# A change to a kernel

A Trainium2 kernel in Tile. Each change is traced through the code before it is run; then its result is given, and at the end why.

## The reference

~~~python
import jax, jax.numpy as jnp
from jax import lax
import numpy as np
D_MODEL = 1024
BATCH = 1
SEQ = 1024
DEPTH = 1
HEAD_DIM = 64
W_CONV = D_MODEL // 2
W_ATTN = D_MODEL - W_CONV
N_CONV_GROUPS = W_CONV // HEAD_DIM
N_ATTN_HEADS = W_ATTN // HEAD_DIM
CONV_K = 3
D_FF = 4 * D_MODEL
PLE_DIM = 256
Q_BLOCK = 128
EPS = 1e-6
IN_COLS = 3 * W_CONV + 3 * W_ATTN
kernel_name = "hymba_shortconv_stickbreaking_hybrid"
def rmsnorm(x, g):
    xf = x.astype(jnp.float32)
    y = xf * lax.rsqrt(jnp.mean(xf * xf, axis=-1, keepdims=True) + EPS)
    return (y * g.astype(jnp.float32)).astype(x.dtype)
def head_rmsnorm(y, g):
    b, s, w = y.shape
    yf = y.astype(jnp.float32).reshape(b, s, w // HEAD_DIM, HEAD_DIM)
    yf = yf * lax.rsqrt(jnp.mean(yf * yf, axis=-1, keepdims=True) + EPS)
    return (yf.reshape(b, s, w) * g.astype(jnp.float32)).astype(y.dtype)
def short_gated_conv(b_gate, c_gate, u, w_conv):
    v = c_gate * u
    y = lax.conv_general_dilated(
        v, w_conv[:, None, :].astype(v.dtype),
        window_strides=(1,), padding=[(CONV_K - 1, 0)],
        dimension_numbers=('NWC', 'WIO', 'NWC'),
        feature_group_count=v.shape[-1])
    return b_gate * y
def stick_breaking_attention(q, k, v):
    b, h, s, dh = q.shape
    n_blk = s // Q_BLOCK
    scale = dh ** -0.5
    qb = q.reshape(b, h, n_blk, Q_BLOCK, dh).transpose(2, 0, 1, 3, 4)
    kf = k.astype(jnp.float32)
    vf = v.astype(jnp.float32)
    key_pos = jnp.arange(s)
    def one_block(args):
        qi, blk = args
        z = jnp.einsum('bhqd,bhkd->bhqk', qi.astype(jnp.float32), kf) * scale
        q_pos = blk * Q_BLOCK + jnp.arange(Q_BLOCK)
        mask = key_pos[None, :] < q_pos[:, None]
        log_keep = jnp.where(mask, jax.nn.log_sigmoid(-z), 0.0)
        suffix = lax.cumsum(log_keep, axis=3, reverse=True) - log_keep
        a = jnp.where(mask, jnp.exp(jax.nn.log_sigmoid(z) + suffix), 0.0)
        return jnp.einsum('bhqk,bhkd->bhqd', a, vf)
    out = lax.map(one_block, (qb, jnp.arange(n_blk)))
    return out.transpose(1, 2, 0, 3, 4).reshape(b, h, s, dh).astype(q.dtype)
def setup_inputs(seed: int = 0) -> dict:
    key = jax.random.key(seed)
    ks = jax.random.split(key, 20)
    f32 = jnp.float32
    def nrm(k, shape, fan_in):
        return jax.random.normal(k, shape, f32) * (fan_in ** -0.5)
    def gain(k, shape):
        return 1.0 + 0.02 * jax.random.normal(k, shape, f32)
    return {
        "x": jax.random.normal(ks[0], (BATCH, SEQ, D_MODEL), f32),
        "p": jax.random.normal(ks[1], (DEPTH, BATCH, SEQ, PLE_DIM), f32),
        "g_mix": gain(ks[2], (DEPTH, D_MODEL)),
        "w_in": nrm(ks[3], (DEPTH, D_MODEL, IN_COLS), D_MODEL),
        "conv_w": nrm(ks[4], (DEPTH, CONV_K, W_CONV), CONV_K),
        "g_conv_out": gain(ks[5], (DEPTH, W_CONV)),
        "g_attn_out": gain(ks[6], (DEPTH, W_ATTN)),
        "w_out": nrm(ks[7], (DEPTH, W_CONV + W_ATTN, D_MODEL), W_CONV + W_ATTN),
        "g_mlp": gain(ks[8], (DEPTH, D_MODEL)),
        "w_up": nrm(ks[9], (DEPTH, D_MODEL, D_FF), D_MODEL),
        "w_down": nrm(ks[10], (DEPTH, D_FF, D_MODEL), D_FF),
        "g_ple": gain(ks[11], (DEPTH, D_MODEL)),
        "w_ple_gate": nrm(ks[12], (DEPTH, D_MODEL, D_MODEL), D_MODEL),
        "w_ple_proj": nrm(ks[13], (DEPTH, PLE_DIM, D_MODEL), PLE_DIM),
        "g_final": gain(ks[14], (D_MODEL,)),
    }
def reference(x, p, g_mix, w_in, conv_w, g_conv_out, g_attn_out, w_out, g_mlp, w_up, w_down,
              g_ple, w_ple_gate, w_ple_proj, g_final):
    b, s, _ = x.shape
    splits = [W_CONV, 2 * W_CONV, 3 * W_CONV, 3 * W_CONV + W_ATTN, 3 * W_CONV + 2 * W_ATTN]
    h = x
    for i in range(DEPTH):
        a = rmsnorm(h, g_mix[i])
        proj = a @ w_in[i]
        cb, cc, cu, q, k, v = jnp.split(proj, splits, axis=-1)
        conv_out = head_rmsnorm(short_gated_conv(cb, cc, cu, conv_w[i]), g_conv_out[i])
        to_heads = lambda t: t.reshape(b, s, N_ATTN_HEADS, HEAD_DIM).transpose(0, 2, 1, 3)
        attn = stick_breaking_attention(to_heads(q), to_heads(k), to_heads(v))
        attn = head_rmsnorm(attn.transpose(0, 2, 1, 3).reshape(b, s, W_ATTN), g_attn_out[i])
        h = h + jnp.concatenate([conv_out, attn], axis=-1) @ w_out[i]
        m = rmsnorm(h, g_mlp[i])
        h = h + jnp.square(jax.nn.relu(m @ w_up[i])) @ w_down[i]
        gate = jax.nn.sigmoid(rmsnorm(h, g_ple[i]) @ w_ple_gate[i])
        h = h + gate * (p[i] @ w_ple_proj[i])
    return rmsnorm(h, g_final)
_first_inputs = setup_inputs
def setup_inputs(seed=0):
    import zlib
    import numpy as np
    out = dict(_first_inputs(seed))
    spreads = {}
    factors = {'g_conv_out': 5.269, 'g_attn_out': 5.317, 'g_mlp': 4.081, 'g_ple': 8.0, 'g_final': 2.88}
    for name, (base, spread) in spreads.items():
        noise = np.random.default_rng([zlib.crc32(name.encode()), seed]).standard_normal(out[name].shape)
        drawn = base * np.exp(spread * noise) if base else spread * noise
        out[name] = __import__('jax').numpy.asarray(drawn.astype(out[name].dtype))
    for name, factor in factors.items():
        out[name] = (out[name] * factor).astype(out[name].dtype)
    return out
_narrow_inputs = setup_inputs
def setup_inputs(seed=0):
    out = dict(_narrow_inputs(seed))
    wider = {'g_conv_out': 3.87, 'g_attn_out': 3.86, 'g_ple': 12.0, 'g_final': 3.25}
    for name, times in wider.items():
        mean = out[name].mean()
        out[name] = (mean + times * (out[name] - mean)).astype(out[name].dtype)
    return out
_drawn_inputs = setup_inputs
def setup_inputs(seed=0):
    import zlib
    import numpy as np
    out = dict(_drawn_inputs(seed))
    spreads = {}
    factors = {}
    for name, (base, spread) in spreads.items():
        noise = np.random.default_rng([zlib.crc32(name.encode()), seed]).standard_normal(out[name].shape)
        drawn = base * np.exp(spread * noise) if base else spread * noise
        out[name] = __import__('jax').numpy.asarray(drawn.astype(out[name].dtype))
    for name, factor in factors.items():
        out[name] = (out[name] * factor).astype(out[name].dtype)
    return out
~~~

## The kernel

This version passes the check below.

~~~python
from collections import deque
from contextlib import ExitStack
import concourse.bass as bass
import concourse.tile as tile
from concourse import mybir
from concourse.masks import make_identity
from concourse._compat import with_exitstack
F32 = mybir.dt.float32
F32R = mybir.dt.float32r
AF = mybir.ActivationFunctionType
ALU = mybir.AluOpType
P = 128
S = 1024
D = 1024
KT = D // P
HB = 512
NH = S // HB
EPS = 1e-6
AHEAD = 1
def MULT_DVE(s0, n):
    return True
class Units:
    def __init__(self, pool, sizes):
        self.pool = pool
        self.free_q = {}
        self.n = 0
        self.count = 0
        for g, k in sizes.items():
            self.free_q[g] = deque(range(self.n, self.n + k))
            self.n += k
    def get(self, group, dtype, shape=(P, S)):
        i = self.free_q[group].popleft()
        self.count += 1
        t = self.pool.tile(list(shape), dtype, name=f"u{self.count}", tag=f"u{i}")
        return (t, i, group)
    def put(self, u, group=None):
        self.free_q[group or u[2]].append(u[1])
    def move(self, src, dst, k):
        for _ in range(k):
            self.free_q[dst].append(self.free_q[src].popleft())
def f32(ap):
    return ap.bitcast(F32)
@with_exitstack
def hybrid_layer_kernel(ctx: ExitStack, tc: tile.TileContext, x, p, g_mix, w_in, conv_w, g_conv_out,
                        g_attn_out, w_out, g_mlp, w_up, w_down, g_ple, w_ple_gate, w_ple_proj,
                        g_final, out):
    nc = tc.nc
    x, p, w_in, conv_w, w_out, w_up, w_down, w_gate, w_proj, out = (
        x[0], p[0, 0], w_in[0], conv_w[0], w_out[0], w_up[0], w_down[0], w_ple_gate[0], w_ple_proj[0], out[0])
    const = ctx.enter_context(tc.tile_pool(name="const", bufs=1))
    small = ctx.enter_context(tc.tile_pool(name="small", bufs=4))
    upool = ctx.enter_context(tc.tile_pool(name="units", bufs=1))
    psum = ctx.enter_context(tc.tile_pool(name="psum", bufs=1, space=bass.MemoryType.PSUM))
    dpool = ctx.enter_context(tc.tile_pool(name="dram", bufs=1, space=bass.MemoryType.DRAM))
    U = Units(upool, {"A": 16, "VY": 10, "QK": 9, "T": 8, "W": 5, "C": 2})
    PS_BUFS = {"mm": 2, "z": 2, "tr": 2, "av": 2}
    def bank(tag):
        return psum.tile([P, HB], F32, name="ps_" + tag, tag=tag, bufs=PS_BUFS[tag])
    ident = const.tile([P, P], F32, name="ident")
    make_identity(nc, ident)
    headmean = const.tile([P, 2], F32, name="headmean")
    nc.vector.memset(headmean, 0.0)
    nc.vector.memset(headmean[0:64, 0:1], 1.0 / 64)
    nc.vector.memset(headmean[64:128, 1:2], 1.0 / 64)
    future = const.tile([P, HB], F32, name="future")
    nc.vector.memset(future, 0.0)
    nc.vector.memset(future[:, HB - P:HB], 1.0)
    nc.gpsimd.affine_select(out=future[:, HB - P:HB], in_=future[:, HB - P:HB], pattern=[[1, P]],
                            compare_op=ALU.is_ge, fill=0.0, base=0, channel_multiplier=-1)
    mhalf = const.tile([P, 16], F32, name="mhalf")
    nc.vector.memset(mhalf, -0.5)
    G_MIX, G_MLP, G_PLE, G_CONV, G_ATTN, CW = 0, 8, 16, 24, 28, 32
    gc = const.tile([P, 44], F32, name="gc")
    def load_gains():
        rows_u = U.get("C", F32, (P, S))
        rows = rows_u[0][0:44, 0:P]
        nc.sync.dma_start(out=rows[0:8], in_=g_mix[0].rearrange("(k p) -> k p", p=P))
        nc.sync.dma_start(out=rows[8:16], in_=g_mlp[0].rearrange("(k p) -> k p", p=P))
        nc.sync.dma_start(out=rows[16:24], in_=g_ple[0].rearrange("(k p) -> k p", p=P))
        nc.sync.dma_start(out=rows[24:28], in_=g_conv_out[0].rearrange("(k p) -> k p", p=P))
        nc.sync.dma_start(out=rows[28:32], in_=g_attn_out[0].rearrange("(k p) -> k p", p=P))
        nc.sync.dma_start(out=rows[32:44], in_=conv_w.rearrange("c (k p) -> (c k) p", p=P))
        gt = bank("tr")
        nc.tensor.transpose(gt[:, 0:44], rows, ident[0:44, 0:44])
        nc.vector.tensor_copy(out=gc, in_=gt[:, 0:44])
        U.put(rows_u)
    def split(raw, hi, lo):
        nc.scalar.copy(out=hi, in_=raw)
        nc.vector.tensor_tensor(out=lo, in0=raw, in1=f32(hi), op=ALU.subtract)
    def rstd_of(src, junk):
        ms = small.tile([P, 1], F32, name="ms")
        nc.scalar.activation(junk, src, AF.Square, accum_out=ms)
        me = small.tile([P, 1], F32, name="me")
        nc.gpsimd.tensor_scalar(out=me, in0=ms, scalar1=1.0 / D, scalar2=EPS, op0=ALU.mult, op1=ALU.add)
        rs = small.tile([P, 1], F32, name="rs")
        nc.gpsimd.tensor_tensor(out=rs, in0=me, in1=mhalf[:, 0:1], op=ALU.pow)
        return rs
    def norm_rows(src, dst):
        rs = rstd_of(src, dst)
        nc.vector.tensor_scalar(out=dst, in0=src, scalar1=rs, scalar2=None, op0=ALU.mult)
    def transposed(rows, gcol, hi, lo):
        for d in range(KT):
            tp = bank("tr")
            for i in range(4):
                nc.tensor.transpose(tp[:, i * P:(i + 1) * P], rows[i][:, d * P:(d + 1) * P], ident)
            h = hi[d // 2][:, d % 2, :]
            g = gc[:, gcol + d:gcol + d + 1]
            nc.scalar.activation(h, tp, AF.Copy, scale=g)
            nc.vector.scalar_tensor_tensor(out=lo[d // 2][:, d % 2, :], in0=tp, scalar=g, in1=f32(h),
                                           op0=ALU.mult, op1=ALU.subtract)
    def act_units(group):
        hi = [U.get(group, F32R, (P, 2, HB)) for _ in range(4)]
        lo = [U.get(group, F32R, (P, 2, HB)) for _ in range(4)]
        return hi, lo
    def tiles(us):
        return [u[0] for u in us]
    def product(ps, ops):
        n = 3 * len(ops)
        i = 0
        for (lh, ll, rh, rl) in ops:
            for a, b in ((lh, rh), (lh, rl), (ll, rh)):
                nc.tensor.matmul(ps, a, b, start=(i == 0), stop=(i == n - 1))
                i += 1
    pp_d = dpool.tile([S, D], F32, name="pp_d")
    def ple_projection():
        wr = U.get("W", F32, (P, S))
        wr2 = U.get("W", F32, (P, S))
        pin = [U.get("T", F32, (P, 4, 256)) for _ in range(2)]
        for h in range(2):
            nc.sync.dma_start(out=pin[h][0], in_=p[h * HB:(h + 1) * HB].rearrange("(t p) e -> p t e", p=P))
        nc.scalar.dma_start(out=wr[0], in_=w_proj[0:P])
        nc.scalar.dma_start(out=wr2[0], in_=w_proj[P:2 * P])
        load_gains()
        wph, wpl = [], []
        for r in (wr, wr2):
            a, b = U.get("W", F32R), U.get("W" if r is wr else "QK", F32R)
            split(r[0], a[0], b[0])
            wph.append(a)
            wpl.append(b)
        ph = [U.get("QK", F32R) for _ in range(2)]
        pl = [U.get("QK", F32R) for _ in range(2)]
        for h in range(2):
            for e in range(2):
                tp = bank("tr")
                for i in range(4):
                    nc.tensor.transpose(tp[:, i * P:(i + 1) * P], pin[h][0][:, i, e * P:(e + 1) * P], ident)
                sl = slice(h * HB, (h + 1) * HB)
                nc.scalar.copy(out=ph[e][0][:, sl], in_=tp)
                nc.vector.tensor_tensor(out=pl[e][0][:, sl], in0=tp, in1=f32(ph[e][0][:, sl]), op=ALU.subtract)
        for u in pin:
            U.put(u)
        U.put(wr)
        U.put(wr2)
        yield
        for tt in range(8):
            ts_ = slice(tt * P, (tt + 1) * P)
            st = U.get("T", F32)
            for dh in range(2):
                ds_ = slice(dh * HB, (dh + 1) * HB)
                ps = bank("mm")
                product(ps, [(ph[e][0][:, ts_], pl[e][0][:, ts_], wph[e][0][:, ds_], wpl[e][0][:, ds_])
                             for e in range(2)])
                nc.scalar.copy(out=st[0][:, ds_], in_=ps)
            nc.sync.dma_start(out=pp_d[ts_], in_=st[0])
            U.put(st)
            yield
        for u in wph + wpl + ph + pl:
            U.put(u)
    ple = ple_projection()
    next(ple)
    aTh, aTl = [], []
    for h in range(NH):
        a, b = act_units("A")
        aTh.append(a)
        aTl.append(b)
    xs = []
    for i in range(8):
        xt = U.get("VY", F32)
        nc.sync.dma_start(out=xt[0], in_=x[i * P:(i + 1) * P])
        xs.append(xt)
    wv_raw = []
    for k in range(4):
        r = U.get("QK", F32, (P, 2, HB))
        nc.sync.dma_start(out=r[0], in_=w_in[k * 256:(k + 1) * 256, 2560:3072].rearrange("(t p) c -> p t c", p=P))
        wv_raw.append(r)
    def norm_half_x(h):
        rows = []
        for i in range(4):
            xn = xs[4 * h + i]
            jk = U.get("C", F32)
            rs = rstd_of(xn[0], jk[0])
            U.put(jk)
            nc.vector.tensor_scalar(out=xn[0], in0=xn[0], scalar1=rs, scalar2=None, op0=ALU.mult)
            rows.append(xn[0])
        transposed(rows, G_MIX, tiles(aTh[h]), tiles(aTl[h]))
    norm_half_x(0)
    for _ in range(4):
        next(ple, None)
    norm_half_x(1)
    for _ in range(5):
        next(ple, None)
    for u in xs:
        U.put(u)
    def aT(h, d, part):
        src = (aTh if part == 0 else aTl)[h]
        return src[d // 2][0][:, d % 2, :]
    wvh, wvl = [], []
    for k in range(4):
        a, b = U.get("T", F32R, (P, 2, HB)), U.get("W", F32R, (P, 2, HB))
        split(wv_raw[k][0], a[0], b[0])
        wvh.append(a)
        wvl.append(b)
        U.put(wv_raw[k])
    V = [[U.get("VY", F32R, (P, 4, 2, P)) for _ in range(2)] for _ in range(4)]
    for st in range(8):
        h, off = st // 4, (st % 4) * P
        ps = bank("mm")
        product(ps, [(aT(h, d, 0)[:, off:off + P], aT(h, d, 1)[:, off:off + P],
                      wvh[d // 2][0][:, d % 2, :], wvl[d // 2][0][:, d % 2, :]) for d in range(KT)])
        for pr in range(4):
            vt = V[pr][st // 4][0][:, st % 4].rearrange("p a (b c) -> p (a b) c", c=64)
            src = ps[:, pr * P:(pr + 1) * P].rearrange("p (a c) -> p a c", c=64)
            hi, lo = vt[:, 0:4:3, :], vt[:, 1:3, :]
            nc.scalar.copy(out=hi, in_=src)
            nc.vector.tensor_tensor(out=lo, in0=src, in1=f32(hi), op=ALU.subtract)
    for u in wvh + wvl:
        U.put(u)
    def load_cols(w, col, group="W"):
        r = U.get(group, F32, (P, KT, P))
        nc.sync.dma_start(out=r[0], in_=w[:, col:col + P].rearrange("(t p) c -> p t c", p=P))
        return r
    def split_cols(r, group="W"):
        hi, lo = U.get(group, F32R, (P, KT, P)), U.get(group, F32R, (P, KT, P))
        split(r[0], hi[0], lo[0])
        U.put(r)
        return hi, lo
    def proj_bank(w2, h, tag="mm", act=None):
        ps = bank(tag)
        get = act or aT
        product(ps, [(w2[0][0][:, d, :], w2[1][0][:, d, :], get(h, d, 0), get(h, d, 1)) for d in range(KT)])
        return ps
    class Stream:
        def __init__(self, cols, w):
            self.cols, self.w = deque(cols), w
            self.raw, self.ready = deque(), deque()
            self._load()
            self._split()
        def _load(self):
            if self.cols:
                self.raw.append(load_cols(self.w, self.cols.popleft()))
        def _split(self):
            if self.raw:
                self.ready.append(split_cols(self.raw.popleft()))
                self._load()
        def next(self):
            self._split()
            return self.ready.popleft()
        def done(self, w2):
            for u in w2:
                U.put(u)
    qcols = lambda pr: [1536 + pr * P, 2048 + pr * P]
    ccols = lambda j: [512 + j * P, 1024 + j * P, j * P]
    order = []
    for pr in range(4):
        if pr == 0:
            order += qcols(0)
        order += ccols(pr)
        if pr < 3:
            order += qcols(pr + 1)
    stream = Stream(order, w_in)
    QK = {}
    def qk_projection(pr):
        w2 = stream.next()
        Q = [U.get("QK", F32R) for _ in range(2)]
        K = [[U.get("QK", F32R) for _ in range(2)] for _ in range(2)]
        QK[pr] = (Q, K)
        for h in range(NH):
            ps = proj_bank(w2, h)
            sl = slice(h * HB, (h + 1) * HB)
            for hd in range(2):
                src = ps[hd * 64:hd * 64 + 64]
                hi = Q[hd][0][hd * 64:hd * 64 + 64, sl]
                lo = Q[hd][0][64 - hd * 64:128 - hd * 64, sl]
                nc.scalar.activation(hi, src, AF.Copy, scale=0.125)
                nc.vector.scalar_tensor_tensor(out=lo, in0=src, scalar=0.125, in1=f32(hi),
                                               op0=ALU.mult, op1=ALU.subtract)
            yield
        stream.done(w2)
        w2 = stream.next()
        for h in range(NH):
            ps = proj_bank(w2, h)
            sl = slice(h * HB, (h + 1) * HB)
            for hd in range(2):
                src = ps[hd * 64:hd * 64 + 64]
                own = slice(hd * 64, hd * 64 + 64)
                oth = slice(64 - hd * 64, 128 - hd * 64)
                K1, K2 = K[hd][0][0], K[hd][1][0]
                nc.scalar.copy(out=K1[own, sl], in_=src)
                nc.scalar.copy(out=K1[oth, sl], in_=src)
                nc.vector.tensor_tensor(out=K2[own, sl], in0=src, in1=f32(K1[own, sl]), op=ALU.subtract)
                nc.vector.tensor_tensor(out=K2[oth, sl], in0=src, in1=f32(K1[own, sl]), op=ALU.subtract)
            yield
        stream.done(w2)
    Y = {}
    def head_norm(y, gcol):
        sq = U.get("C", F32)
        nc.scalar.activation(sq[0], y, AF.Square)
        st = bank("tr")
        for t in range(8):
            nc.tensor.matmul(st[:, 2 * t:2 * t + 2], sq[0][:, t * P:(t + 1) * P], headmean, start=True, stop=True)
        ms = small.tile([P, 16], F32, name="hms")
        nc.vector.tensor_scalar(out=ms, in0=st[:, 0:16], scalar1=EPS, scalar2=None, op0=ALU.add)
        rs = small.tile([P, 16], F32, name="hrs")
        nc.gpsimd.tensor_tensor(out=rs, in0=ms, in1=mhalf, op=ALU.pow)
        nc.vector.tensor_copy(out=sq[0].rearrange("p (a b) -> p a b", b=64),
                              in_=rs.unsqueeze(2).broadcast_to([P, 16, 64]))
        for h in range(NH):
            r = bank("tr")
            for t in range(4):
                nc.tensor.transpose(r[:, t * P:(t + 1) * P], sq[0][:, (4 * h + t) * P:(4 * h + t + 1) * P], ident)
            sl = slice(h * HB, (h + 1) * HB)
            nc.vector.scalar_tensor_tensor(out=y[:, sl], in0=y[:, sl], scalar=gc[:, gcol:gcol + 1], in1=r,
                                           op0=ALU.mult, op1=ALU.mult)
        U.put(sq)
    def conv_tile(j):
        y = U.get("VY", F32)
        Y[j] = y
        cv = U.get("C", F32)
        v = cv[0]
        w2 = stream.next()
        for h in range(NH):
            ps = proj_bank(w2, h)
            nc.scalar.copy(out=v[:, h * HB:(h + 1) * HB], in_=ps)
            yield
        stream.done(w2)
        w2 = stream.next()
        for h in range(NH):
            sl = slice(h * HB, (h + 1) * HB)
            ps = proj_bank(w2, h)
            nc.vector.tensor_tensor(out=v[:, sl], in0=ps, in1=v[:, sl], op=ALU.mult)
            yield
        stream.done(w2)
        tap = lambda k: gc[:, CW + 4 * k + j:CW + 4 * k + j + 1]
        nc.gpsimd.tensor_scalar(out=y[0], in0=v, scalar1=tap(2), scalar2=1.0, op0=ALU.mult, op1=ALU.mult)
        nc.vector.scalar_tensor_tensor(out=y[0][:, 1:], in0=v[:, :S - 1], scalar=tap(1), in1=y[0][:, 1:],
                                       op0=ALU.mult, op1=ALU.add)
        nc.vector.scalar_tensor_tensor(out=y[0][:, 2:], in0=v[:, :S - 2], scalar=tap(0), in1=y[0][:, 2:],
                                       op0=ALU.mult, op1=ALU.add)
        U.put(cv)
        w2 = stream.next()
        for h in range(NH):
            sl = slice(h * HB, (h + 1) * HB)
            ps = proj_bank(w2, h)
            nc.vector.tensor_tensor(out=y[0][:, sl], in0=ps, in1=y[0][:, sl], op=ALU.mult)
            yield
        stream.done(w2)
        head_norm(y[0], G_CONV + j)
    def attend_front(pr, hd, c):
        Q, K = QK[pr]
        q, k1, k2 = Q[hd][0], K[hd][0][0], K[hd][1][0]
        both = c < 2
        if both:
            ku, bu = U.get("T", F32), U.get("T", F32)
        views, units = [], []
        for i, tb in enumerate((2 * c, 2 * c + 1)):
            n = P * (tb + 1)
            if both:
                keep, beta = ku[0][:, i * HB:i * HB + n], bu[0][:, i * HB:i * HB + n]
            else:
                ku, bu = U.get("T", F32), U.get("T", F32)
                keep, beta = ku[0][:, 0:n], bu[0][:, 0:n]
            for s0 in ((HB, 0) if n > HB else (0,)):
                s1 = min(s0 + HB, n)
                z = bank("z")
                for j, k in enumerate((k1, k2)):
                    nc.tensor.matmul(z[:, :s1 - s0], q[:, tb * P:(tb + 1) * P], k[:, s0:s1],
                                     start=(j == 0), stop=(j == 1))
                nc.scalar.activation(keep[:, s0:s1], z[:, :s1 - s0], AF.Sigmoid, scale=-1.0)
                nc.scalar.activation(beta[:, s0:s1], z[:, :s1 - s0], AF.Sigmoid)
                rev = keep[:, s0:s1][:, ::-1]
                if s1 == n:
                    w = s1 - s0
                    dg = beta[:, n - P:n]
                    nc.gpsimd.affine_select(out=dg, in_=dg, pattern=[[-1, P]], compare_op=ALU.is_gt, fill=0.0,
                                            base=0, channel_multiplier=1)
                    nc.vector.tensor_tensor_scan(out=rev, data0=rev, data1=future[:, HB - w:HB][:, ::-1],
                                                 initial=1.0, op0=ALU.mult, op1=ALU.max)
                    e = n - 1
                else:
                    nc.vector.tensor_tensor_scan(out=rev, data0=rev, data1=rev, initial=keep[:, s1:s1 + 1],
                                                 op0=ALU.mult, op1=ALU.bypass)
                    e = s1
                (nc.vector if MULT_DVE(s0, n) else nc.gpsimd).tensor_tensor(
                    out=beta[:, s0:e], in0=beta[:, s0:e], in1=keep[:, s0 + 1:e + 1], op=ALU.mult)
            views.append(beta)
            if not both:
                U.put(ku)
                units.append(bu)
        if both:
            U.put(ku)
            units.append(bu)
        return views, units
    def attend_back(pr, hd, c, a):
        y = Y[4 + pr][0]
        av = bank("av")[:, 0:256]
        n = 2 * c + 2
        for jp in range(c + 1):
            tp = bank("tr")
            diag = jp == c
            blocks = [(2 * jp, 0), (2 * jp, 1)] + ([] if diag else [(2 * jp + 1, 0)]) + [(2 * jp + 1, 1)]
            for i, (j, t) in enumerate(blocks):
                nc.tensor.transpose(tp[:, i * P:(i + 1) * P], a[0][t][:, j * P:(j + 1) * P], ident)
            w = len(blocks) * P
            aT2 = U.get("T", F32R, (P, 2, HB))
            ah, al = aT2[0][:, 0, :], aT2[0][:, 1, :]
            nc.scalar.copy(out=ah[:, :w], in_=tp[:, :w])
            nc.vector.tensor_tensor(out=al[:, :w], in0=tp[:, :w], in1=f32(ah[:, :w]), op=ALU.subtract)
            for jj in range(2):
                j = 2 * jp + jj
                v = V[pr][j // 4][0][:, j % 4, hd, :]
                t0 = P if (diag and jj) else 0
                c0 = 256 * jj
                for part in (ah, al):
                    nc.tensor.matmul(av[:, t0:256], v, part[:, c0:c0 + 256 - t0],
                                     start=(j == 0 and part is ah), stop=(j == n - 1 and part is al))
            U.put(aT2)
        for u in a[1]:
            U.put(u)
        own = slice(hd * 64, hd * 64 + 64)
        oth = slice(64 - hd * 64, 128 - hd * 64)
        tmp = small.tile([P, 256], F32, name="avt", bufs=1)
        nc.scalar.copy(out=tmp[own], in_=av[oth])
        nc.vector.tensor_tensor(out=y[own, c * 256:(c + 1) * 256], in0=av[own], in1=tmp[own], op=ALU.add)
    def attention(pr):
        Y[4 + pr] = U.get("VY", F32)
        todo = deque()
        Q, K = QK[pr]
        for hd in range(2):
            for c in range(4):
                todo.append((hd, c, attend_front(pr, hd, c)))
                if len(todo) > AHEAD:
                    attend_back(pr, *todo.popleft())
                if c == 3:
                    U.put(Q[hd])
                    for u in K[hd]:
                        U.put(u)
                yield c + 1
        while todo:
            attend_back(pr, *todo.popleft())
        head_norm(Y[4 + pr][0], G_ATTN + pr)
        for u in V[pr]:
            U.put(u)
        yield 1
    for _ in qk_projection(0):
        pass
    def run(pr, *gens):
        fill = (step for g in gens for step in g())
        n_fill = {0: 10, 1: 10, 2: 10, 3: 14}[pr]
        done, acc = 0, 0.0
        for w in attention(pr):
            acc += w * n_fill / 21.0
            while done < int(acc):
                next(fill, None)
                done += 1
        for _ in fill:
            pass
    h1 = []
    def load_rows(w, f, group):
        r = U.get(group, F32)
        nc.sync.dma_start(out=r[0], in_=w[f * P:(f + 1) * P])
        return r
    def split_unit(r, group):
        a, b = U.get(group, F32R), U.get(group, F32R)
        split(r[0], a[0], b[0])
        U.put(r)
        return a, b
    def out_bank(fs, y2, w2, tt, dh):
        ts_, ds_ = slice(tt * P, (tt + 1) * P), slice(dh * HB, (dh + 1) * HB)
        ps = bank("mm")
        product(ps, [(y2[f][0][0][:, ts_], y2[f][1][0][:, ts_], w2[f][0][0][:, ds_], w2[f][1][0][:, ds_])
                     for f in range(fs)])
        nc.vector.tensor_tensor(out=h1[tt][0][:, ds_], in0=ps, in1=h1[tt][0][:, ds_], op=ALU.add)
    def out_conv():
        for h in range(NH):
            for u in aTh[h] + aTl[h]:
                U.put(u)
        y2, w2 = [], []
        for f in range(4):
            w2.append(split_unit(load_rows(w_out, f, "W"), "A"))
            y2.append(split_unit(Y[f], "A"))
        for tt in range(8):
            u = U.get(["VY", "VY", "VY", "VY", "QK", "QK", "QK", "W"][tt], F32)
            nc.sync.dma_start(out=u[0], in_=x[tt * P:(tt + 1) * P])
            h1.append(u)
            for dh in range(2):
                out_bank(4, y2, w2, tt, dh)
            yield
        for a, b in y2 + w2:
            U.put(a)
            U.put(b)
    run(0, lambda: conv_tile(0), lambda: qk_projection(1))
    run(1, lambda: conv_tile(1), lambda: qk_projection(2))
    run(2, lambda: conv_tile(2), lambda: qk_projection(3))
    run(3, lambda: conv_tile(3), out_conv)
    U.move("T", "W", 7)
    U.move("C", "W", 2)
    U.move("QK", "W", 6)
    def load_half(w, k, dh):
        r = U.get("W", F32, (P, 2, HB))
        nc.sync.dma_start(out=r[0], in_=w[k * 256:(k + 1) * 256, dh * HB:(dh + 1) * HB]
                          .rearrange("(t p) c -> p t c", p=P))
        return r
    def split_half(r):
        a, b = U.get("W", F32R, (P, 2, HB)), U.get("W", F32R, (P, 2, HB))
        split(r[0], a[0], b[0])
        U.put(r)
        return a, b
    mTh, mTl = [None, None], [None, None]
    def norm_half(h, src, gcol, group, tmp):
        hi, lo = act_units(group)
        rows = [U.get(tmp, F32) for _ in range(4)]
        for i in range(4):
            norm_rows(src[4 * h + i][0], rows[i][0])
        transposed([r[0] for r in rows], gcol, tiles(hi), tiles(lo))
        for r in rows:
            U.put(r)
        return hi, lo
    y2, w2 = [], []
    for f in range(4):
        w2.append(split_unit(load_rows(w_out, 4 + f, "W"), "A"))
        y2.append(split_unit(Y[4 + f], "W"))
    for tt in range(8):
        for dh in range(2):
            out_bank(4, y2, w2, tt, dh)
        if tt == 3:
            mTh[0], mTl[0] = norm_half(0, h1, G_MLP, "A", "W")
    for a, b in y2 + w2:
        U.put(a)
        U.put(b)
    mTh[1], mTl[1] = norm_half(1, h1, G_MLP, "A", "W")
    U.move("VY", "W", len(U.free_q["VY"]))
    U.move("QK", "W", len(U.free_q["QK"]))
    def mT(h, d, part):
        src = (mTh if part == 0 else mTl)[h]
        return src[d // 2][0][:, d % 2, :]
    G = 2
    NG = 32 // G
    def load_up(g):
        r = [U.get("W", F32, (P, 4, 256)) for _ in range(2)]
        for k in range(2):
            nc.sync.dma_start(out=r[k][0], in_=w_up[k * HB:(k + 1) * HB, g * 256:(g + 1) * 256]
                              .rearrange("(t p) c -> p t c", p=P))
        return r
    def split_up(r):
        res = []
        for k in range(2):
            a, b = U.get("W", F32R, (P, 4, 256)), U.get("W", F32R, (P, 4, 256))
            split(r[k][0], a[0], b[0])
            U.put(r[k])
            res.append((a, b))
        return res
    def up(g, w2):
        hid = []
        for f in range(G):
            hid.append((U.get("W", F32R), U.get("W", F32R)))
        for h in range(NH):
            sl = slice(h * HB, (h + 1) * HB)
            for f in range(G):
                fs = slice(f * P, (f + 1) * P)
                ps = bank("mm")
                product(ps, [(w2[d // 4][0][0][:, d % 4, fs], w2[d // 4][1][0][:, d % 4, fs],
                              mT(h, d, 0), mT(h, d, 1)) for d in range(KT)])
                r = U.get("W", F32)
                rr, s2 = r[0][:, 0:HB], r[0][:, HB:2 * HB]
                hi, lo = hid[f][0][0][:, sl], hid[f][1][0][:, sl]
                nc.scalar.activation(rr, ps, AF.Relu)
                nc.scalar.activation(hi, rr, AF.Square)
                nc.vector.tensor_tensor(out=s2, in0=rr, in1=rr, op=ALU.mult)
                nc.vector.tensor_tensor(out=lo, in0=s2, in1=f32(hi), op=ALU.subtract)
                U.put(r)
        for a, b in w2:
            U.put(a)
            U.put(b)
        return hid
    def load_down(g):
        r = []
        for f in range(G):
            u = U.get("W", F32)
            nc.sync.dma_start(out=u[0], in_=w_down[(g * G + f) * P:(g * G + f + 1) * P])
            a, b = U.get("W", F32R), U.get("W", F32R)
            split(u[0], a[0], b[0])
            U.put(u)
            r.append((a, b))
        return r
    dtags = ["z", "tr", "av"]
    dcount = [0]
    def down(hid, w2, after=None):
        for tt in range(8):
            ts_ = slice(tt * P, (tt + 1) * P)
            for dh in range(2):
                ds_ = slice(dh * HB, (dh + 1) * HB)
                ps = bank(dtags[dcount[0] % 3])
                dcount[0] += 1
                product(ps, [(hid[f][0][0][:, ts_], hid[f][1][0][:, ts_], w2[f][0][0][:, ds_], w2[f][1][0][:, ds_])
                             for f in range(G)])
                nc.vector.tensor_tensor(out=h1[tt][0][:, ds_], in0=ps, in1=h1[tt][0][:, ds_], op=ALU.add)
            if after:
                after(tt)
        for a, b in list(hid) + list(w2):
            U.put(a)
            U.put(b)
    wu = split_up(load_up(0))
    hid_prev = None
    wd_prev = None
    for g in range(NG):
        raw = load_up(g + 1) if g + 1 < NG else None
        wd = load_down(g)
        hid = up(g, wu)
        if raw:
            wu = split_up(raw)
        if hid_prev:
            down(hid_prev, wd_prev)
        hid_prev, wd_prev = hid, wd
    nTh, nTl = [None, None], [None, None]
    def after(tt):
        if tt == 3:
            nTh[0], nTl[0] = norm_half(0, h1, G_PLE, "A", "W")
    U.put_mT = [u for hh in range(2) for u in mTh[hh] + mTl[hh]]
    for u in U.put_mT:
        U.put(u, "W" if u in mTh[0] + mTl[0] else None)
    wg = []
    for dh in range(2):
        wg.append([split_half(load_half(w_gate, k, dh)) for k in range(4)])
        if dh == 0:
            down(hid_prev, wd_prev, after)
    nTh[1], nTl[1] = norm_half(1, h1, G_PLE, "W", "W")
    gf = U.get("W", F32)
    nc.sync.dma_start(out=gf[0], in_=g_final.partition_broadcast(P))
    for tt in range(8):
        h, off = tt // 4, (tt % 4) * P
        pp = U.get("W", F32)
        nc.sync.dma_start(out=pp[0], in_=pp_d[tt * P:(tt + 1) * P])
        for dh in range(2):
            ds_ = slice(dh * HB, (dh + 1) * HB)
            ps = bank("mm")
            product(ps, [(nTh[h][d // 2][0][:, d % 2, off:off + P], nTl[h][d // 2][0][:, d % 2, off:off + P],
                          wg[dh][d // 2][0][0][:, d % 2, :], wg[dh][d // 2][1][0][:, d % 2, :])
                         for d in range(KT)])
            sg = U.get("W", F32)
            nc.scalar.activation(sg[0][:, 0:HB], ps, AF.Sigmoid)
            nc.vector.tensor_tensor(out=sg[0][:, HB:2 * HB], in0=sg[0][:, 0:HB], in1=pp[0][:, ds_], op=ALU.mult)
            nc.vector.tensor_tensor(out=h1[tt][0][:, ds_], in0=sg[0][:, HB:2 * HB], in1=h1[tt][0][:, ds_], op=ALU.add)
            U.put(sg)
        rs = rstd_of(h1[tt][0], pp[0])
        nc.vector.scalar_tensor_tensor(out=h1[tt][0], in0=h1[tt][0], scalar=rs, in1=gf[0],
                                       op0=ALU.mult, op1=ALU.mult)
        nc.sync.dma_start(out=out[tt * P:(tt + 1) * P], in_=h1[tt][0])
        U.put(pp)
_INS = ['x', 'p', 'g_mix', 'w_in', 'conv_w', 'g_conv_out', 'g_attn_out', 'w_out', 'g_mlp', 'w_up', 'w_down',
        'g_ple', 'w_ple_gate', 'w_ple_proj', 'g_final']
def kernel(**inputs):
    import numpy as _np
    import concourse.bacc as _bacc
    from concourse.bass_utils import run_bass_kernel_spmd as _run
    nc = _bacc.Bacc("TRN2", target_bir_lowering=False, num_devices=1)
    arrays, args = {}, []
    for name in _INS:
        a = _np.ascontiguousarray(inputs[name])
        arrays[f"in_{name}"] = a
        args.append(nc.dram_tensor(f"in_{name}", a.shape, mybir.dt.from_np(a.dtype), kind="ExternalInput").ap())
    args.append(nc.dram_tensor("out_h", (1, S, D), F32, kind="ExternalOutput").ap())
    with tile.TileContext(nc, schedule_with_timeline_sim=True) as tc:
        hybrid_layer_kernel(tc, *args)
    r = _run(nc, [arrays], core_ids=[0])
    return r.results[0]["out_h"]
~~~

## The check

Each version is built for the chip and then run in the instruction-level simulator with its race detector on. The run must end, and the outputs must be finite and agree with the reference within bounds. A version can fail by a data race, a semaphore race, a deadlock, NaN or inf, wrong values, a read of memory that it has not written, or a refusal by the build. The simulator fills memory that was never written with NaN and refuses most reads of bytes that still belong to an earlier tile. Tile gives a tile its slot at its first write; tiles of one tag take their slots in the order in which the code first writes them, while other ready work may be reordered; a deadlock over slots is found when the kernel is built. The race detector takes semaphore waits and drains, with what follows from them, as order. Queue order serves between TensorE's matmuls and transposes, except in the row-tile case below; on another engine it does not order a compute instruction's write after an earlier compute instruction's read, whatever the distance. It also counts as data races, when nothing orders them, two engines on one PSUM bank and 32-partition quadrant, reads included; two matmuls from different row tiles of one tiling mode into one bank and quadrant; and two Pool instructions in which different Q7 cores both read or both write the same 16 partitions, the cores being counted from each operand's start partition. A wait on an engine's compute instruction covers its earlier compute instructions. Most reads of SBUF or PSUM bytes last written under another tensor's name are refused, padding included.

## Change 1, to the kernel above

~~~diff
--- before.py
+++ after.py
@@ -16,9 +16,8 @@
 HB = 512
 NH = S // HB
 EPS = 1e-6
-AHEAD = 1
-def MULT_DVE(s0, n):
-    return True
+LAG = 2
+QUOTA = 10.0
 class Units:
     def __init__(self, pool, sizes):
         self.pool = pool
@@ -114,13 +113,17 @@
         return hi, lo
     def tiles(us):
         return [u[0] for u in us]
-    def product(ps, ops):
+    def product_steps(ps, ops):
         n = 3 * len(ops)
         i = 0
         for (lh, ll, rh, rl) in ops:
             for a, b in ((lh, rh), (lh, rl), (ll, rh)):
                 nc.tensor.matmul(ps, a, b, start=(i == 0), stop=(i == n - 1))
                 i += 1
+            yield 3
+    def product(ps, ops):
+        for _ in product_steps(ps, ops):
+            pass
     pp_d = dpool.tile([S, D], F32, name="pp_d")
     def ple_projection():
         wr = U.get("W", F32, (P, S))
@@ -234,11 +237,9 @@
         split(r[0], hi[0], lo[0])
         U.put(r)
         return hi, lo
-    def proj_bank(w2, h, tag="mm", act=None):
-        ps = bank(tag)
-        get = act or aT
-        product(ps, [(w2[0][0][:, d, :], w2[1][0][:, d, :], get(h, d, 0), get(h, d, 1)) for d in range(KT)])
-        return ps
+    def proj_bank(ps, w2, h):
+        yield from product_steps(ps, [(w2[0][0][:, d, :], w2[1][0][:, d, :], aT(h, d, 0), aT(h, d, 1))
+                                      for d in range(KT)])
     class Stream:
         def __init__(self, cols, w):
             self.cols, self.w = deque(cols), w
@@ -269,13 +270,17 @@
             order += qcols(pr + 1)
     stream = Stream(order, w_in)
     QK = {}
+    qk_ready = set()
     def qk_projection(pr):
+        while len(U.free_q["QK"]) < 6:
+            yield 0
         w2 = stream.next()
         Q = [U.get("QK", F32R) for _ in range(2)]
         K = [[U.get("QK", F32R) for _ in range(2)] for _ in range(2)]
         QK[pr] = (Q, K)
         for h in range(NH):
-            ps = proj_bank(w2, h)
+            ps = bank("mm")
+            yield from proj_bank(ps, w2, h)
             sl = slice(h * HB, (h + 1) * HB)
             for hd in range(2):
                 src = ps[hd * 64:hd * 64 + 64]
@@ -284,11 +289,11 @@
                 nc.scalar.activation(hi, src, AF.Copy, scale=0.125)
                 nc.vector.scalar_tensor_tensor(out=lo, in0=src, scalar=0.125, in1=f32(hi),
                                                op0=ALU.mult, op1=ALU.subtract)
-            yield
         stream.done(w2)
         w2 = stream.next()
         for h in range(NH):
-            ps = proj_bank(w2, h)
+            ps = bank("mm")
+            yield from proj_bank(ps, w2, h)
             sl = slice(h * HB, (h + 1) * HB)
             for hd in range(2):
                 src = ps[hd * 64:hd * 64 + 64]
@@ -299,12 +304,13 @@
                 nc.scalar.copy(out=K1[oth, sl], in_=src)
                 nc.vector.tensor_tensor(out=K2[own, sl], in0=src, in1=f32(K1[own, sl]), op=ALU.subtract)
                 nc.vector.tensor_tensor(out=K2[oth, sl], in0=src, in1=f32(K1[own, sl]), op=ALU.subtract)
-            yield
         stream.done(w2)
+        qk_ready.add(pr)
     Y = {}
     def head_norm(y, gcol):
         sq = U.get("C", F32)
         nc.scalar.activation(sq[0], y, AF.Square)
+        yield 2
         st = bank("tr")
         for t in range(8):
             nc.tensor.matmul(st[:, 2 * t:2 * t + 2], sq[0][:, t * P:(t + 1) * P], headmean, start=True, stop=True)
@@ -314,6 +320,7 @@
         nc.gpsimd.tensor_tensor(out=rs, in0=ms, in1=mhalf, op=ALU.pow)
         nc.vector.tensor_copy(out=sq[0].rearrange("p (a b) -> p a b", b=64),
                               in_=rs.unsqueeze(2).broadcast_to([P, 16, 64]))
+        yield 2
         for h in range(NH):
             r = bank("tr")
             for t in range(4):
@@ -321,25 +328,29 @@
             sl = slice(h * HB, (h + 1) * HB)
             nc.vector.scalar_tensor_tensor(out=y[:, sl], in0=y[:, sl], scalar=gc[:, gcol:gcol + 1], in1=r,
                                            op0=ALU.mult, op1=ALU.mult)
+            if h == 0:
+                yield 1
         U.put(sq)
     def conv_tile(j):
-        y = U.get("VY", F32)
-        Y[j] = y
         cv = U.get("C", F32)
         v = cv[0]
         w2 = stream.next()
         for h in range(NH):
-            ps = proj_bank(w2, h)
+            ps = bank("mm")
+            yield from proj_bank(ps, w2, h)
             nc.scalar.copy(out=v[:, h * HB:(h + 1) * HB], in_=ps)
-            yield
         stream.done(w2)
         w2 = stream.next()
         for h in range(NH):
             sl = slice(h * HB, (h + 1) * HB)
-            ps = proj_bank(w2, h)
+            ps = bank("mm")
+            yield from proj_bank(ps, w2, h)
             nc.vector.tensor_tensor(out=v[:, sl], in0=ps, in1=v[:, sl], op=ALU.mult)
-            yield
         stream.done(w2)
+        while not U.free_q["VY"]:
+            yield 0
+        y = U.get("VY", F32)
+        Y[j] = y
         tap = lambda k: gc[:, CW + 4 * k + j:CW + 4 * k + j + 1]
         nc.gpsimd.tensor_scalar(out=y[0], in0=v, scalar1=tap(2), scalar2=1.0, op0=ALU.mult, op1=ALU.mult)
         nc.vector.scalar_tensor_tensor(out=y[0][:, 1:], in0=v[:, :S - 1], scalar=tap(1), in1=y[0][:, 1:],
@@ -350,11 +361,23 @@
         w2 = stream.next()
         for h in range(NH):
             sl = slice(h * HB, (h + 1) * HB)
-            ps = proj_bank(w2, h)
+            ps = bank("mm")
+            yield from proj_bank(ps, w2, h)
             nc.vector.tensor_tensor(out=y[0][:, sl], in0=ps, in1=y[0][:, sl], op=ALU.mult)
-            yield
         stream.done(w2)
-        head_norm(y[0], G_CONV + j)
+        defer(head_norm(y[0], G_CONV + j))
+    slot = [0]
+    deferred = []
+    def defer(g):
+        deferred.append([slot[0] + next(g), g])
+    def run_deferred(everything=False):
+        for d in list(deferred):
+            while d in deferred and (everything or d[0] <= slot[0]):
+                due = next(d[1], None)
+                if due is None:
+                    deferred.remove(d)
+                else:
+                    d[0] = slot[0] + due
     def attend_front(pr, hd, c):
         Q, K = QK[pr]
         q, k1, k2 = Q[hd][0], K[hd][0][0], K[hd][1][0]
@@ -369,6 +392,9 @@
             else:
                 ku, bu = U.get("T", F32), U.get("T", F32)
                 keep, beta = ku[0][:, 0:n], bu[0][:, 0:n]
+            views.append(beta)
+            if i == 1 or not both:
+                units.append(bu)
             for s0 in ((HB, 0) if n > HB else (0,)):
                 s1 = min(s0 + HB, n)
                 z = bank("z")
@@ -390,80 +416,89 @@
                     nc.vector.tensor_tensor_scan(out=rev, data0=rev, data1=rev, initial=keep[:, s1:s1 + 1],
                                                  op0=ALU.mult, op1=ALU.bypass)
                     e = s1
-                (nc.vector if MULT_DVE(s0, n) else nc.gpsimd).tensor_tensor(
+                (nc.vector if s0 > 0 else nc.gpsimd).tensor_tensor(
                     out=beta[:, s0:e], in0=beta[:, s0:e], in1=keep[:, s0 + 1:e + 1], op=ALU.mult)
-            views.append(beta)
-            if not both:
-                U.put(ku)
-                units.append(bu)
-        if both:
-            U.put(ku)
-            units.append(bu)
-        return views, units
-    def attend_back(pr, hd, c, a):
-        y = Y[4 + pr][0]
-        av = bank("av")[:, 0:256]
+                if s0 == 0 and (i == 1 or not both):
+                    U.put(ku)
+                yield views, units
+    def back_transposes(ch, jp):
+        c, views = ch["c"], ch["views"]
+        tp = bank("tr")
+        diag = jp == c
+        blocks = [(2 * jp, 0), (2 * jp, 1)] + ([] if diag else [(2 * jp + 1, 0)]) + [(2 * jp + 1, 1)]
+        for i, (j, t) in enumerate(blocks):
+            nc.tensor.transpose(tp[:, i * P:(i + 1) * P], views[t][:, j * P:(j + 1) * P], ident)
+        w = len(blocks) * P
+        aT2 = U.get("T", F32R, (P, 2, HB))
+        ah, al = aT2[0][:, 0, :], aT2[0][:, 1, :]
+        nc.scalar.copy(out=ah[:, :w], in_=tp[:, :w])
+        nc.vector.tensor_tensor(out=al[:, :w], in0=tp[:, :w], in1=f32(ah[:, :w]), op=ALU.subtract)
+        if diag:
+            for u in ch["units"]:
+                U.put(u)
+        return aT2
+    def back_values(ch, jp, aT2):
+        pr, hd, c = ch["pr"], ch["hd"], ch["c"]
+        ah, al = aT2[0][:, 0, :], aT2[0][:, 1, :]
+        diag = jp == c
         n = 2 * c + 2
-        for jp in range(c + 1):
-            tp = bank("tr")
-            diag = jp == c
-            blocks = [(2 * jp, 0), (2 * jp, 1)] + ([] if diag else [(2 * jp + 1, 0)]) + [(2 * jp + 1, 1)]
-            for i, (j, t) in enumerate(blocks):
-                nc.tensor.transpose(tp[:, i * P:(i + 1) * P], a[0][t][:, j * P:(j + 1) * P], ident)
-            w = len(blocks) * P
-            aT2 = U.get("T", F32R, (P, 2, HB))
-            ah, al = aT2[0][:, 0, :], aT2[0][:, 1, :]
-            nc.scalar.copy(out=ah[:, :w], in_=tp[:, :w])
-            nc.vector.tensor_tensor(out=al[:, :w], in0=tp[:, :w], in1=f32(ah[:, :w]), op=ALU.subtract)
-            for jj in range(2):
-                j = 2 * jp + jj
-                v = V[pr][j // 4][0][:, j % 4, hd, :]
-                t0 = P if (diag and jj) else 0
-                c0 = 256 * jj
-                for part in (ah, al):
-                    nc.tensor.matmul(av[:, t0:256], v, part[:, c0:c0 + 256 - t0],
-                                     start=(j == 0 and part is ah), stop=(j == n - 1 and part is al))
-            U.put(aT2)
-        for u in a[1]:
-            U.put(u)
-        own = slice(hd * 64, hd * 64 + 64)
-        oth = slice(64 - hd * 64, 128 - hd * 64)
-        tmp = small.tile([P, 256], F32, name="avt", bufs=1)
-        nc.scalar.copy(out=tmp[own], in_=av[oth])
-        nc.vector.tensor_tensor(out=y[own, c * 256:(c + 1) * 256], in0=av[own], in1=tmp[own], op=ALU.add)
-    def attention(pr):
-        Y[4 + pr] = U.get("VY", F32)
-        todo = deque()
-        Q, K = QK[pr]
-        for hd in range(2):
-            for c in range(4):
-                todo.append((hd, c, attend_front(pr, hd, c)))
-                if len(todo) > AHEAD:
-                    attend_back(pr, *todo.popleft())
-                if c == 3:
+        if jp == 0:
+            ch["av"] = bank("av")[:, 0:256]
+            if hd == 0 and c == 0:
+                Y[4 + pr] = U.get("VY", F32)
+        av = ch["av"]
+        for jj in range(2):
+            j = 2 * jp + jj
+            v = V[pr][j // 4][0][:, j % 4, hd, :]
+            t0 = P if (diag and jj) else 0
+            c0 = 256 * jj
+            for part in (ah, al):
+                nc.tensor.matmul(av[:, t0:256], v, part[:, c0:c0 + 256 - t0],
+                                 start=(j == 0 and part is ah), stop=(j == n - 1 and part is al))
+        U.put(aT2)
+        if diag:
+            y = Y[4 + pr][0]
+            own = slice(hd * 64, hd * 64 + 64)
+            oth = slice(64 - hd * 64, 128 - hd * 64)
+            tmp = small.tile([P, 256], F32, name="avt", bufs=1)
+            nc.scalar.copy(out=tmp[own], in_=av[oth])
+            nc.vector.tensor_tensor(out=y[own, c * 256:(c + 1) * 256], in0=av[own], in1=tmp[own], op=ALU.add)
+            if hd == 1 and c == 3:
+                for u in V[pr]:
+                    U.put(u)
+                defer(head_norm(y, G_ATTN + pr))
+    backq = deque()
+    pend = deque()
+    def attention_slots():
+        def fronts():
+            for pr in range(4):
+                while pr not in qk_ready:
+                    yield -1
+                for hd in range(2):
+                    for c in range(4):
+                        ch = {"pr": pr, "hd": hd, "c": c}
+                        for views, units in attend_front(pr, hd, c):
+                            ch["views"], ch["units"] = views, units
+                            yield pr
+                        for jp in range(c + 1):
+                            backq.append((slot[0] + LAG, ch, jp))
+                    Q, K = QK[pr]
                     U.put(Q[hd])
                     for u in K[hd]:
                         U.put(u)
-                yield c + 1
-        while todo:
-            attend_back(pr, *todo.popleft())
-        head_norm(Y[4 + pr][0], G_ATTN + pr)
-        for u in V[pr]:
-            U.put(u)
-        yield 1
-    for _ in qk_projection(0):
-        pass
-    def run(pr, *gens):
-        fill = (step for g in gens for step in g())
-        n_fill = {0: 10, 1: 10, 2: 10, 3: 14}[pr]
-        done, acc = 0, 0.0
-        for w in attention(pr):
-            acc += w * n_fill / 21.0
-            while done < int(acc):
-                next(fill, None)
-                done += 1
-        for _ in fill:
-            pass
+        fr = fronts()
+        live = True
+        while live or backq or pend:
+            slot[0] += 1
+            if pend:
+                back_values(*pend.popleft())
+            if backq and backq[0][0] <= slot[0]:
+                _, ch, jp = backq.popleft()
+                pend.append((ch, jp, back_transposes(ch, jp)))
+            run_deferred()
+            if live and len(U.free_q["T"]) >= 3:
+                live = next(fr, None) is not None
+            yield
     h1 = []
     def load_rows(w, f, group):
         r = U.get(group, F32)
@@ -477,7 +512,7 @@
     def out_bank(fs, y2, w2, tt, dh):
         ts_, ds_ = slice(tt * P, (tt + 1) * P), slice(dh * HB, (dh + 1) * HB)
         ps = bank("mm")
-        product(ps, [(y2[f][0][0][:, ts_], y2[f][1][0][:, ts_], w2[f][0][0][:, ds_], w2[f][1][0][:, ds_])
+        yield from product_steps(ps, [(y2[f][0][0][:, ts_], y2[f][1][0][:, ts_], w2[f][0][0][:, ds_], w2[f][1][0][:, ds_])
                      for f in range(fs)])
         nc.vector.tensor_tensor(out=h1[tt][0][:, ds_], in0=ps, in1=h1[tt][0][:, ds_], op=ALU.add)
     def out_conv():
@@ -493,15 +528,33 @@
             nc.sync.dma_start(out=u[0], in_=x[tt * P:(tt + 1) * P])
             h1.append(u)
             for dh in range(2):
-                out_bank(4, y2, w2, tt, dh)
-            yield
+                yield from out_bank(4, y2, w2, tt, dh)
         for a, b in y2 + w2:
             U.put(a)
             U.put(b)
-    run(0, lambda: conv_tile(0), lambda: qk_projection(1))
-    run(1, lambda: conv_tile(1), lambda: qk_projection(2))
-    run(2, lambda: conv_tile(2), lambda: qk_projection(3))
-    run(3, lambda: conv_tile(3), out_conv)
+    def fillers():
+        for pr in range(4):
+            yield from conv_tile(pr)
+            if pr < 3:
+                yield from qk_projection(pr + 1)
+        yield from out_conv()
+    with tc.manual_schedule(engines={mybir.EngineType.PE}):
+        for _ in qk_projection(0):
+            pass
+        fill = fillers()
+        credit = 0.0
+        for _ in attention_slots():
+            credit += QUOTA
+            while credit > 0:
+                n = next(fill, None)
+                if not n:
+                    credit = min(credit, 0)
+                    break
+                credit -= n
+        for n in fill:
+            slot[0] += 0.2 * n / QUOTA
+            run_deferred()
+        run_deferred(True)
     U.move("T", "W", 7)
     U.move("C", "W", 2)
     U.move("QK", "W", 6)
@@ -531,7 +584,8 @@
         y2.append(split_unit(Y[4 + f], "W"))
     for tt in range(8):
         for dh in range(2):
-            out_bank(4, y2, w2, tt, dh)
+            for _ in out_bank(4, y2, w2, tt, dh):
+                pass
         if tt == 3:
             mTh[0], mTl[0] = norm_half(0, h1, G_MLP, "A", "W")
     for a, b in y2 + w2:
~~~

### Trace

1. The hunks, in order.
- Constants: `LAG = 2` and `QUOTA = 10.0` replace `AHEAD` and `MULT_DVE`.
- `product_steps` yields 3 after each group of three matmuls. `product` drains it.
- `proj_bank` becomes a generator over a caller's "mm" bank.
- `qk_projection` waits for six free "QK" units and sets `qk_ready`.
- `head_norm` becomes a generator with three yields. It holds a "C" unit, uses "tr" banks and rewrites `y`.
- `conv_tile` takes its "VY" unit later and ends with `defer(head_norm(...))`.
- `defer` and `run_deferred` are new and keyed to `slot[0]`.
- `attend_front` yields per segment. The multiply for `s0 == 0` goes to Pool.
- `attend_back` splits into `back_transposes` and `back_values`, with `backq` and `pend` between them.
- `attention_slots`, `fillers` and the PE manual schedule replace `run`. `out_bank` is a generator.

2. Does splitting a product disturb its PSUM group? `start=(i == 0)` and `stop=(i == n - 1)` keep one counter for the whole generator. The filler is one sequential chain, so only one "mm" bank is open at a time. Front work uses "z", back work "tr" and "av", which are other banks, so no `start` clears another open group's bits. `backq` is FIFO, so one chunk's "av" closes before the next opens.

3. Can "T" (8 units) run empty at a `popleft`? A front step needs `len(U.free_q["T"]) >= 3` and takes at most two, leaving at least one. `back_transposes` takes one, and `back_values` returns the previous one first in each slot. Free units plus `pend` never fall below one after a slot, so each get succeeds. A chunk in its front with c = 2 or 3 holds at most three units, so the gate reopens once `backq` drains. No stall arises there.

4. Are `ku` and `bu` released too early? For c < 2, n is at most 512, so only s0 = 0 exists, and `ku` is put at i = 1 after its last multiply. For c = 3, i = 0, segments 512 and 0 run, and `ku` goes at s0 = 0. `bu` is put in the diagonal `back_transposes`, after the PE reads are issued. Both puts follow the last access.

5. The Pool multiply at s0 = 0, n = 1024: e = 512, reading `keep[:, 1:513]`. Column 512 was written by the s0 = 512 scan. All operands are in SBUF and start at partition 0, so each Q7 core stays on its own partitions. Waits on the shared tiles are Tile's. This closes.

6. "QK" (9 units): pair 0 holds 6 and 3 are free. `qk_projection(1)` yields 0 until the fronts of pair 0 put their six. A zero sets credit to at most 0 and breaks, so attention continues. After those puts `fronts` yields -1 until `pr in qk_ready`, and the filler then advances. Neither side waits for ever.

7. "VY" (10 units): V takes 8, and Y[0] and Y[4] take the last two. `conv_tile(1)` waits for V[0]'s two. Y[5] is taken in a `back_values` after the one that puts V[0], so one unit remains for it. The same holds for pairs 2 and 3, since conv pr+1 starts only after the fronts of pair pr.

8. "C" (2 units): a conv tile holds `cv` for about 96 matmuls, near 10 slots. A deferred norm lives 2+2+1 slots. Before the next `cv` comes a qk projection of 96 matmuls, again near 10 slots, so the conv norm has ended. `cv` plus an attention norm is two. No empty queue.

9. Does every deferred `head_norm` finish before its `y` is consumed? For Y[0..2], a whole projection and another conv tile come between. For Y[4..7], the last block calls `run_deferred(True)` before the second output product. That leaves Y[3].

10. `fillers` at pr = 3 runs `yield from conv_tile(3)`, skips qk, then `yield from out_conv()`. The end of `conv_tile(3)` is `stream.done(w2)` and `defer(head_norm(y[0], G_CONV + j))`. The call `slot[0] + next(g)` executes only `sq` and the Square, stopping at `yield 2`. No yield stands between that and the body of `out_conv`. In the same `next(fill)`, `out_conv` loops f = 0..3 and executes `y2.append(split_unit(Y[f], "A"))` before its first yield.

11. At f = 3, `split(r[0], a[0], b[0])` therefore copies Y[3] before `scalar_tensor_tensor(out=y[:, sl] ...)` has multiplied by the gain and the inverse rms. `run_deferred` is called only in the slot loop or after a filler step, so it cannot intervene. Tile orders accesses as the code writes them: the later in-place write waits for these reads, and the split keeps the raw conv product. The dependency is a tracked WAR, so no race is reported.

12. Does the late norm collide with another tile instead? `split_unit` puts Y[3]'s unit into "VY". Conv 3 ends about 15 slots into pair 3's 24 front steps, so V[3] is still held and "VY" holds the units of Y[0..3] in order. `h1[3]` takes Y[3]'s unit after 3 × 2 × 12 = 72 matmuls, about 7 slots later. The norm ends by slot +5. Its writes precede the new tile's first write, so neither a slot cycle nor a stale read follows.

13. Remaining capacity: `out_conv` needs 16 "A" units and has 16; "QK" has the three it takes; the stream has returned all "W". `U.move` counts see the full queues: 7 of 8 "T", 2 "C" after `run_deferred(True)`, 6 of 9 "QK" with three held by h1.

14. Size of the error: channels 384..511 of the mix enter `w_out` without per-head normalisation and without `g_conv_out`, whose mean is about 5.27. One eighth of the mixed features is wrong in every row, by several times, and the error passes through the MLP to the output. All values stay finite.

15. Weighing: pools, banks and release order hold by steps 2 to 8, 12 and 13. The one fault found is certain on every schedule, because it lies in the traced order of the code. The forecast is finite output that disagrees with the reference.

Verdict before the run: it gives wrong values (chance of passing: 4 in 100).

### Result

The version gave wrong values.

~~~text
output 0 (1, 1024, 1024): relative error 3.277e-01 (under 2e-2 is asked for); farthest at (0, 116, 949): -0.33465489745140076 for 5.14674711227417
~~~

## Trying a fix

Steps 9 to 11 found this: `out_conv` splits `Y[3]` while its deferred `head_norm` has only issued the Square, giving the finite 3.277e-01 in output 0. `out_conv` must start after `deferred` empties; waiting in `fillers` keeps the spacing, and the other norms already finish before use.

~~~diff
--- before.py
+++ after.py
@@ -538,4 +538,6 @@
             if pr < 3:
                 yield from qk_projection(pr + 1)
+        while deferred:
+            yield 1
         yield from out_conv()
     with tc.manual_schedule(engines={mybir.EngineType.PE}):
~~~

The split of `Y[3]` is now written after both in-place writes of its norm, so it reads the normalised tile. Each 1 spends credit in the slot loop and advances `slot[0]` by 0.02 in the tail, so the wait ends in either place; a 0 would stay for ever in the tail. The delay of about five slots takes no unit or bank. The remaining risk is a smaller value error that this one hid. Chance of passing: 92 in 100.

The patched version passed the check.

The pass confirms that output 0 agrees once the wait stands, and bears out the forecast; the patched version was not run on a chip. The patch cures the fault and adds a little more order than it needs. "`out_conv` must start after `deferred` empties" is too strong: only the split of `Y[3]` has to follow its norm. The loads and the first three splits are now written after it too. Deferral stays.

## Why change 1 failed

The deciding rule is Tile's: dependencies follow the order in which the code makes its accesses, so a write issued after a read is ordered behind it and the read keeps the old value. Before the change `conv_tile` ran `head_norm` to its end before `out_conv` could start. A chip would compute wrong values too, since the program itself is wrong (not run).

The trace in hindsight. The forecast was right. Steps 10 and 11 decided it. The recounts hold: 24 matmuls per projection bank, 96 for four banks, 3 × 2 × 12 = 72 before `h1[3]`, 24 front steps in a pair, norm yields 2 + 2 + 1. Steps 6, 7 and 12 each err on a point that does not touch the verdict. `fronts` puts `Q[hd]` and `K[hd]` after each head, so the three units of the first head and the three already free let `qk_projection(1)` start; it does not wait for all six of step 6. The reason in step 7 falls with this: conv pr+1 can start before the fronts of pair pr end. Y[6] and Y[7] still get a unit, since a conv tile takes only one of the two that a `V[pr]` puts. Conv 3 can likewise start before the fronts of pair 3, so the 15 slots of step 12 are no firm count; `V[3]` is held either way. The patched version's pass shows no deadlock, race or refusal on the pools, which settles for the simulator the doubts in steps 3 to 8 and 13, and no second value fault behind the first. The order in step 12 no longer arises there, since the norm precedes the release of `Y[3]`'s unit. Step 14 gave no figure for the final error; the result supplies it.

To carry over. When a step that rewrites a buffer in place is deferred behind a generator, find each consumer of that buffer and check that the deferred work is issued to its end before it, through enough yields or an explicit drain, above all for the last item, where no other filler step stands between it and its consumer. When a wait by yielding is added, check that the final drain loop still advances its clock on what the wait yields; a zero may leave it standing.
